# A change to a kernel

A Trainium2 kernel in raw Bass. Each change is traced through the code before it is run; then its result is given, and at the end why.

## The inputs

From the reference program:

~~~python
D_MODEL = 1024
BATCH = 1
SEQ = 2048
DEPTH = 1
DEC_BATCH = 8
DEC_SEQ = 8
PAST_LEN = 16384
PAGE_SIZE = 128
PLE_DIM = 256
MIX_WIDTH = D_MODEL
POOL_WIDTH = MIX_WIDTH // 2
POOL_WINDOWS = (2, 4, 8, 16)
POOL_GROUPS = len(POOL_WINDOWS)
POOL_GROUP_DIM = POOL_WIDTH // POOL_GROUPS
POOL_BUF = max(POOL_WINDOWS) - 1
GLA_VDIM = MIX_WIDTH - POOL_WIDTH
GLA_HEADS = 4
GLA_HEAD_V = GLA_VDIM // GLA_HEADS
GLA_KDIM = GLA_VDIM // 2
GLA_HEAD_K = GLA_KDIM // GLA_HEADS
GLA_GATE_RANK = 16
GLA_GATE_NORMALIZER = 16.0
GLA_CHUNK = 64
D_FF = 2816
CONV_W = 3
CONV_BUF = CONV_W - 1
EPS = 1e-6
SPLIT_IDX = (
    POOL_WIDTH,
    POOL_WIDTH + GLA_KDIM,
    POOL_WIDTH + 2 * GLA_KDIM,
    POOL_WIDTH + 2 * GLA_KDIM + GLA_VDIM,
    POOL_WIDTH + 2 * GLA_KDIM + GLA_VDIM + GLA_GATE_RANK,
)
IN_PROJ_DIM = SPLIT_IDX[-1] + GLA_VDIM
kernel_name = "pool_gla_hybrid_decode_step"
_drawn_inputs = setup_inputs
def setup_inputs(seed: int = 0) -> dict:
    key = jax.random.key(seed)
    ks = list(jax.random.split(key, 32))
    ctr = [0]
    def nrm(shape, scale):
        kk = ks[ctr[0]]
        ctr[0] += 1
        return jax.random.normal(kk, shape, jnp.float32) * scale
    def gain(shape):
        return 1.0 + nrm(shape, 0.02)
    Ld = (DEPTH,)
    return {
        "x_prompt": nrm((BATCH, SEQ, D_MODEL), 1.0),
        "x_sample": nrm((DEC_BATCH, DEC_SEQ, D_MODEL), 1.0),
        "state_pool": nrm(Ld + (DEC_BATCH, POOL_BUF, POOL_WIDTH), 1.0),
        "state_gla": nrm(Ld + (DEC_BATCH, GLA_HEADS, GLA_HEAD_K, GLA_HEAD_V), 1.0),
        "state_conv": nrm(Ld + (DEC_BATCH, CONV_BUF, D_FF), 1.0),
        "p_prompt": nrm(Ld + (BATCH, SEQ, PLE_DIM), 1.0),
        "p_sample": nrm(Ld + (DEC_BATCH, DEC_SEQ, PLE_DIM), 1.0),
        "g_pre_mix": gain(Ld + (D_MODEL,)),
        "w_in": nrm(Ld + (D_MODEL, IN_PROJ_DIM), D_MODEL ** -0.5),
        "w_gk2": nrm(Ld + (GLA_GATE_RANK, GLA_KDIM), GLA_GATE_RANK ** -0.5),
        "b_gk2": nrm(Ld + (GLA_KDIM,), 0.02),
        "w_pool": nrm(Ld + (POOL_GROUPS, POOL_GROUP_DIM, POOL_GROUP_DIM), POOL_GROUP_DIM ** -0.5),
        "pool_scale": gain(Ld + (POOL_WIDTH,)),
        "gla_norm": gain(Ld + (GLA_HEAD_V,)),
        "w_o": nrm(Ld + (MIX_WIDTH, D_MODEL), MIX_WIDTH ** -0.5),
        "g_post_mix": gain(Ld + (D_MODEL,)),
        "g_pre_ffn": gain(Ld + (D_MODEL,)),
        "w_up": nrm(Ld + (D_MODEL, 2 * D_FF), D_MODEL ** -0.5),
        "w_conv": nrm(Ld + (CONV_W, D_FF), CONV_W ** -0.5),
        "b_conv": nrm(Ld + (D_FF,), 0.02),
        "w_down": nrm(Ld + (D_FF, D_MODEL), D_FF ** -0.5),
        "g_post_ffn": gain(Ld + (D_MODEL,)),
        "w_ple": nrm(Ld + (PLE_DIM, D_MODEL), PLE_DIM ** -0.5),
        "w_ple_gate": nrm(Ld + (D_MODEL, D_MODEL), D_MODEL ** -0.5),
    }
def setup_inputs(seed=0):
    import zlib
    import numpy as np
    out = dict(_drawn_inputs(seed))
    spreads = {}
    factors = {'b_gk2': 6.265,
     'pool_scale': 4.401,
     'gla_norm': 6.177,
     'g_post_mix': 3.602,
     'g_pre_ffn': 2.809,
     'b_conv': 5.246,
     'g_post_ffn': 4.94}
    for name, (base, spread) in spreads.items():
        noise = np.random.default_rng([zlib.crc32(name.encode()), seed]).standard_normal(out[name].shape)
        drawn = base * np.exp(spread * noise) if base else spread * noise
        out[name] = __import__('jax').numpy.asarray(drawn.astype(out[name].dtype))
    for name, factor in factors.items():
        out[name] = (out[name] * factor).astype(out[name].dtype)
    return out
~~~

## The kernel

This version passes the check below. Parts that the changes do not touch are left out, as marked.

~~~python
from contextlib import ExitStack
import itertools
import concourse.bass as bass
from concourse import mybir
F32 = mybir.dt.float32
F32R = mybir.dt.float32r
U8 = mybir.dt.uint8
ALU = mybir.AluOpType
ACT = mybir.ActivationFunctionType
P = 128
D = 1024
KD = D // P
# ... lines 13 to 18 left out
FF = 2816
NF = FF // P
# ... lines 21 to 24 left out
LEVELS = (64, 32, 16, 8, 4, 2, 1)
TILES = ((0, 256, NS), (256, 384, 0), (640, 384, 0), (1024, 384, 0), (1408, 384, 0), (1792, 256, 0))
NT = len(TILES)
LAST = NT - 1
TM = 384
# ... lines 30 to 35 left out
DOWN_PARTS = ((0, 8), (8, 7), (15, 7))
SLOTS = 4
GBANKS = 3
# ... lines 39 to 41 left out
Y_PIECES = (((0, 3), (3, 6), (6, 8)), ((0, 4), (4, 7), (7, 8)))
# ... lines 43 to 49 left out
def plan():
    units, outs, ticks = [], [], []
    def ple(t, s):
# ... lines 53 to 94 left out
    t, kind, m = unit
    return t == LAST and (kind == "in" and m % 2 == 1 or kind == "gate" and m >= 3)
UNITS, OUTS, TICKS = plan()
# ... lines 98 to 109 left out
class Signal:
    def __init__(self, sem, counts, step=1):
        self.sem, self.step, self.seen = sem, step, 0
        self.first = [sum(counts[:t]) for t in range(len(counts) + 1)]
    def did(self, instruction, t, j=0):
        assert self.seen == self.first[t] + j, (self.seen, self.first, t, j)
        self.seen += 1
        instruction.then_inc(self.sem, self.step)
# ... lines 118 to 121 left out
    def at(self, t, j=0):
        assert t >= 0
        return self.sem, (self.first[t] + j + 1) * self.step
# ... lines 125 to 127 left out
    def did(self, instruction):
        self.n += 1
        instruction.then_inc(self.sem, 1)
    def now(self):
        return self.sem, self.n
def hybrid_layer(nc, x_feat, p_feat, z_feat, g_feat, state_gla, packed,
# ... lines 134 to 136 left out
    with ctx:
        base = [nc.sbuf_base + 31 & ~31]
        top = nc.sbuf_usable_end
        def region(words):
            o = base[0]
            base[0] += (4 * words + 31) // 32 * 32
            assert base[0] <= top, (base[0], top)
            return o
        def at(name, shape, offset, dtype=F32):
            return nc.alloc_sbuf_tensor_at(name, shape, dtype, offset=offset)
        def own(name, shape, dtype=F32):
            n = mybir.dt.size(dtype)
            for s in shape[1:]:
                n *= s
            return at(name, shape, region((n + 3) // 4), dtype)
# ... lines 152 to 167 left out
        of_seq = own("of_seq", [NS, NSEQ])
        of_head = own("of_head", [P, 2])
        first_rows = own("first_rows", [P, P])
        pair_rows = own("pair_rows", [P, P], F32R)
        second_row = own("second_row", [P, 1])
        eps = own("eps", [P, 1])
        const = own("const", [P, C_ALL])
        edge = own("edge", [P, POOLG, 16])
        z_past = own("z_past", [P, POOLG, 16])
        g_past = own("g_past", [P, 2, NF])
        g_state = own("g_state", [P, NSEQ, 2, NF])
        g_tail = own("g_tail", [P, NSEQ, 2, NF])
        S = own("S", [P, 4, 2, P])
        gains = const[:, C_GAINS:C_GAINS + 32].rearrange("p (m k) -> p m k", k=KD)
        taps = const[:, C_TAPS:C_TAPS + 3 * NF].rearrange("p (m k) -> p m k", k=NF)
        bias_conv = const[:, C_BCONV:C_BCONV + NF]
# ... lines 184 to 189 left out
        slot_at = [region(KD * P) for _ in range(SLOTS)]
        stage = [at(f"stage{s}", [P, KD, P], slot_at[s]) for s in range(SLOTS)]
        w_lo = [at(f"w_lo{s}", [P, KD, P], slot_at[s], F32R) for s in range(SLOTS)]
        hi_at = [region(KD * P) for _ in range(SLOTS)]
        w_hi = [at(f"w_hi{s}", [P, KD, P], hi_at[s], F32R) for s in range(SLOTS)]
        w_whole = [at(f"w_whole{s}", [P, KD, P], hi_at[s]) for s in range(SLOTS)]
# ... lines 196 to 208 stand in the diff
        xg_lo = mixer.put("xg_lo", [P, KD, TM], F32R)
        kT = mixer.put("kT", [P, 2, TM])
        qT = mixer.put("qT", [P, 2, TM])
# ... lines 212 to 224 left out
        after = Space(opnd_at, 2 * 2 * TM + 2 * 2 * CM * 64)
        win = [after.put(f"win{g}", [P, ZM]) for g in range(POOLG)]
        ple = at("ple", [P, 4, TM], v_at)
# ... lines 228 to 231 left out
        first = Space(xg_at, 2 * KD * TM)
        kd_m = first.put("kd_m", [NS, NSEQ, 2 * P])
        z_in = first.put("z_in", [P, NSEQ * HIST * POOLG])
        z_state = first.put("z_state", [P, NSEQ * HIST * POOLG])
        A_s = first.put("A_s", [NS, 2, 2, NS])
        down_at = region(KD * TM)
        ffn_out = at("ffn_out", [P, KD, TM], down_at)
# ... lines 239 to 242 left out
        yf = [conv.put(f"yf{n}", [P, TM]) for n in range(2)]
# ... lines 244 to 263 left out
        sq = at("sq", [P, 2, TM], sq_at)
# ... lines 265 to 270 left out
        total = own("total", [P, TM])
# ... lines 272 to 277 left out
        G = [ctx.enter_context(nc.psum_tensor(f"G{n}", [P, 512], F32)) for n in range(GBANKS)]
        X = [ctx.enter_context(nc.psum_tensor(f"X{n}", [P, 512], F32)) for n in range(8 - GBANKS)]
        def sem(name):
            return ctx.enter_context(nc.semaphore(name))
        def signal(name, counts=1, step=1):
            return Signal(sem(name), [counts] * NT if isinstance(counts, int) else counts, step)
        per_chunk = [chunks(t) for t in range(NT)]
        built, const_loaded, tables_loaded = sem("built"), sem("const_loaded"), sem("tables_loaded")
        landed = [sem(f"landed{s}") for s in range(SLOTS)]
        kept = [sem(f"kept{s}") for s in range(SLOTS)]
        hi_made, lo_made, ticks = sem("hi_made"), sem("lo_made"), sem("ticks")
        emptied = [sem(f"emptied{b}") for b in range(GBANKS)]
# ... lines 290 to 299 left out
        gk_abs_read, gk_logged, gk_min_made = signal("gk_abs_read"), signal("gk_logged"), signal("gk_min_made")
        cum_made = signal("cum_made", 2)
        qk_made, diag_made, diag_taken = signal("qk_made"), signal("diag_made"), signal("diag_taken")
        gap_made, decayed, operands = signal("gap_made", 7), signal("decayed", 7), signal("operands", 7)
        scored, taken = signal("scored", 7), signal("taken", 7)
        opnd_cleared = signal("opnd_cleared", 4)
        kd_gap_made, kd_decayed, cum_decayed = signal("kd_gap_made"), signal("kd_decayed"), signal("cum_decayed")
        kd_made, qb_made, kd_turned, kd_copied = signal("kd_made"), signal("qb_made"), signal("kd_turned"), signal("kd_copied")
        state_summed, state_made = signal("state_summed", per_chunk), signal("state_made", per_chunk)
        chunk_out, chunk_copied = signal("chunk_out", per_chunk), signal("chunk_copied", per_chunk)
# ... lines 310 to 312 left out
        out_squared, heads_summed, heads_rooted = signal("out_squared"), signal("heads_summed"), signal("heads_rooted")
        heads_spread = signal("heads_spread")
        rms_high_made, rms_rows_made = signal("rms_high_made", [0, 0] + [1] * (LAST - 1)), signal("rms_rows_made", [0, 0] + [1] * (LAST - 1))
        head_scaled, heads_gated = signal("head_scaled", HEADS), signal("heads_gated")
        pool_scaled, folds_made = sem("pool_scaled"), sem("folds_made")
        pool_hi_made, pool_lo_made = signal("pool_hi_made", POOLG), signal("pool_lo_made", POOLG)
        head_hi_made, head_lo_made = signal("head_hi_made", HEADS), signal("head_lo_made", HEADS)
        windows_made, z_saved = signal("windows_made", POOLG), signal("z_saved")
        u_made = signal("u_made", POOLG)
        o_squared, o_added, o_summed, o_rooted = signal("o_squared", KD), signal("o_added", KD - 1), signal("o_summed"), signal("o_rooted")
        mixed_made, x_mixed = signal("mixed_made", KD), signal("x_mixed", KD)
        f_hi_made, f_lo_made = signal("f_hi_made", KD), signal("f_lo_made", KD)
        f_squared, f_added, f_summed, f_rooted = signal("f_squared", KD), signal("f_added", [0] + [KD - 1] * LAST), signal("f_summed", [0] + [1] * LAST), signal("f_rooted")
        first_f_taken = sem("first_f_taken")
        past_put, past_saved = signal("past_put", NF), signal("past_saved", NF)
# ... lines 328 to 333 stand in the diff
        xg_hi_made, xg_lo_made = signal("xg_hi_made", KD), signal("xg_lo_made", KD)
        p_hi_made, p_lo_made = signal("p_hi_made"), signal("p_lo_made")
        gated, y_added = signal("gated", KD), signal("y_added", KD)
        def width(t):
            return TILES[t][1] + TILES[t][2]
# ... lines 339 to 359 left out
        def out_bank(name):
            n = OUT_NO[name]
            return n % GBANKS, n // GBANKS
        def evacuated(name):
            bank, before = out_bank(name)
            return emptied[bank], before + 1
# ... lines 366 to 378 left out
        def tick(name):
            return ticks, TICK_NO[name] + 1
# ... lines 381 to 389 left out
        def _(sp):
# ... lines 391 to 398 left out
            def keep_los(n):
                for k in range(keep_next[0], n + 1):
                    if FOLDED[k]:
                        sp.wait_ge(hi_made, HIS_MADE[k])
                        sp.dma_start(kept_hi[UNITS[k][2]], exact(w_hi[k % SLOTS][:, :, :])).then_inc(kept[k % SLOTS], 16)
                    if KEEP_LO[k]:
                        sp.wait_ge(lo_made, LOS_MADE[k])
                        sp.dma_start(kept_lo[KEPT_NO[UNITS[k][1:]]], exact(w_lo[k % SLOTS][:, :, :])).then_inc(
                            kept[k % SLOTS], 16)
                keep_next[0] = n + 1
            def load_unit(n):
                unit = UNITS[n]
                if n >= SLOTS:
                    keep_los(n - SLOTS + 1)
                    sp.wait_ge(*end_tick(UNITS[n - SLOTS]))
                    if KEEP_LO[n - SLOTS]:
                        sp.wait_ge(*keeping(n - SLOTS))
                if LOADS_BOTH[n]:
                    s = n % SLOTS
                    sp.dma_start(exact(w_hi[s][:, :, :]), kept_hi[unit[2]]).then_inc(landed[s], 16)
                    sp.dma_start(exact(w_lo[s][:, :, :]), kept_lo[KEPT_NO[unit[1:]]]).then_inc(landed[s], 16)
                    return
                if LOADS_LO[n]:
                    s = n % SLOTS
                    sp.dma_start(w_whole[s][:, :, :], source(unit)).then_inc(landed[s], 16)
                    sp.dma_start(exact(w_lo[s][:, :, :]), kept_lo[KEPT_NO[unit[1:]]]).then_inc(landed[s], 16)
# ... lines 425 to 428 left out
                sp.dma_start(dst, source(unit)).then_inc(landed[n % SLOTS], 16)
# ... lines 430 to 433 left out
            def store_y(t, a):
                first, last = Y_PIECES[t == LAST][a]
# ... lines 436 to 454 left out
            for n in range(SLOTS, len(UNITS)):
# ... lines 456 to 479 left out
                if (kind, m) == ("down", 10) and t == 0:
                    sp.wait_ge(*past_saved.at(0, NF - 1))
                    sp.dma_start(conv_sample[:, :, :, :], g_tail[:, :, :, :]).then_inc(others_stored, 16)
                if (kind, m) == ("down", 16) and t == LAST:
# ... lines 484 to 490 left out
                    sp.wait_ge(*past_saved.at(LAST, NF - 1))
# ... lines 492 to 499 left out
        def _(pool):
# ... lines 501 to 551 left out
            for t in range(NT):
                np_, zw = prompt(t), 16 + prompt(t) + (24 * NSEQ if small(t) else 0)
                if t:
                    pool.wait_ge(*tick((t - 1, "down", 3 * KD - 1)))
# ... lines 556 to 568 left out
                for g, w in enumerate(WINDOWS):
                    pool.wait_ge(*evacuated((t, "in", 8 + g)))
# ... lines 571 to 591 left out
                for f in range(NF):
# ... lines 593 to 596 left out
                    else:
                        pool.wait_ge(*f_lo_made.at(t, KD - 1))
                        if t:
                            pool.wait_ge(*past_saved.at(t - 1, NF - 1))
# ... lines 601 to 606 left out
                    pool.wait_ge(*evacuated((t, "up", 2 * f)))
# ... lines 608 to 612 left out
        def _(act):
# ... lines 614 to 619 left out
            def one_hi(n):
                if n < len(UNITS) and FOLDED[n]:
# ... lines 622 to 624 left out
                    act.wait_ge(folds_made, UNITS[n][2] + 1)
                    act.activation(w_hi[s][:, 0:POOLG, :].rearrange("p k c -> p (k c)"), X[fold_bank(n)][:, :],
                                   ACT.Copy).then_inc(hi_made, 1)
                elif n < len(UNITS) and not NATIVE[n] and not LOADS_BOTH[n]:
# ... lines 629 to 631 left out
                    act.activation(w_hi[s][:, 0:parts, :], whole[:, 0:parts, :], ACT.Copy).then_inc(hi_made, 1)
# ... lines 633 to 637 left out
            def square(src, ring, start, t, m, squared, added):
                if m >= 3:
                    act.wait_ge(*added.at(t, m - 3))
                out = ring[:, m % 2, :] if m else start
                squared.did(act.activation(out[:, 0:width(t)], src[:, 0:width(t)], ACT.Square), t, m)
# ... lines 643 to 681 left out
            def evacuate_in(t, m):
# ... lines 683 to 686 left out
                b, _n = out_bank((t, "in", m))
                w, np_ = width(t), prompt(t)
                act.wait_ge(*tick((t, "in", m)))
# ... lines 690 to 700 left out
                last.then_inc(emptied[b], 1)
# ... lines 702 to 712 left out
            def copy_v(t, c):
                b, _n = out_bank((t, "v", c))
                rows = P if c < chunks(t) else NS
                act.wait_ge(*tick((t, "v", c)))
                act.activation(v_tok[0:rows, c, :], G[b][0:rows, :], ACT.Copy).then_inc(emptied[b], 1)
# ... lines 718 to 725 left out
            def copy_out(t, c):
                first = 0 if c % 2 else 3
# ... lines 728 to 746 left out
            def pool_split(t, g):
                act.wait_ge(*u_made.at(t, g))
                act.wait_ge(*tick((t, "in", 15)))
                last = act.activation(h_hi[:, g, 0:prompt(t)], win[g][:, 16:16 + prompt(t)], ACT.Copy)
                if small(t):
                    last = act.activation(h_hi[:, g, prompt(t):width(t)].rearrange("p (s t) -> p s t", t=SLEN),
                                          of_samples(win[g], t)[:, :, 16:24], ACT.Copy)
# ... lines 754 to 757 left out
            def head_split(t, h):
                act.wait_ge(*head_scaled.at(t, h))
                head_hi_made.did(act.activation(h_hi[:, 4 + h, 0:width(t)], outT[:, h, 0:width(t)], ACT.Copy), t, h)
            def evacuate_o(t, m):
                b, _n = out_bank((t, "o", m))
                act.wait_ge(*tick((t, "o", m)))
                square(G[b], sq, total, t, m, o_squared, o_added)
                act.activation(mixed[:, m, 0:width(t)], G[b][:, 0:width(t)], ACT.Copy).then_inc(emptied[b], 1)
# ... lines 766 to 768 left out
            def f_split(t, m):
                w = width(t)
                act.wait_ge(*x_mixed.at(t, m))
                f_hi_made.did(act.activation(h_hi[:, m, 0:w], xr[t % 2][:, m, 0:w], ACT.Copy, scale=gains[:, 2, m:m + 1]), t, m)
            def f_square(t, m):
                square(xr[t % 2][:, m, :], sq, total, t, m, f_squared, f_added)
# ... lines 775 to 787 stand in the diff
                    last = act.activation(c[:, np_:w].rearrange("p (s t) -> p s t", t=SLEN), xs[:, :, 2:10],
                                          ACT.Identity, scale=tap, bias=bias)
                tap2_made.did(last, t, f)
                if f == 0:
                    act.preload_act_table(ACT.Gelu_apprx_tanh)
# ... lines 793 to 799 stand in the diff
                y_hi_made.did(act.activation(y_hi[:, f, 0:width(t)], yf[f % 2][:, 0:width(t)], ACT.Copy), t, f)
            def evacuate_down(t, m):
                b, _n = out_bank((t, "down", m))
                act.wait_ge(*tick((t, "down", 3 * m + 2)))
# ... lines 804 to 811 stand in the diff
            def x_split(t, m):
                act.wait_ge(*x_done.at(t, m))
# ... lines 814 to 820 stand in the diff
                act.wait_ge(*tick((t, "ple", m)))
                if t < LAST and 4 <= m < KD - 1:
                    act.wait_ge(*gated.at(t, m - 4))
                act.activation(ple_block(t, m)[:, 0:width(t)], G[b][:, 0:width(t)], ACT.Copy).then_inc(emptied[b], 1)
            def evacuate_gate(t, m):
                b, _n = out_bank((t, "gate", m))
                act.wait_ge(*tick((t, "gate", m)))
                if m >= 2:
                    act.wait_ge(*y_added.at(t, m - 2))
                act.activation(sig[:, m % 2, 0:width(t)], G[b][:, 0:width(t)], ACT.Sigmoid).then_inc(emptied[b], 1)
            def finish(n):
                t, kind, m = UNITS[n]
                if kind == "in":
                    evacuate_in(t, m)
                elif kind == "o":
# ... lines 836 to 841 stand in the diff
            for m in range(KD):
                square_x(0, m)
            act.wait_ge(built, 4)
            root_x(0)
# ... lines 846 to 852 left out
            for n, (t, kind, m) in enumerate(UNITS):
# ... lines 854 to 859 left out
                rounds_last = kind == "ple" or (kind, m) == ("gate", 0) and t < LAST or (kind, m, t) == ("o", 0, 0)
# ... lines 861 to 917 left out
                if (kind, m) == ("ple", 1) and t < LAST:
# ... lines 919 to 927 left out
                if kind == "up":
                    f = m // 2
                    if m == 0:
                        if t == 0:
                            root_o(t)
                            make_hi(n + 3)
                            for k in range(KD):
                                f_split(t, k)
                                first_square(xr[0][:, k, :], sq, total, k, f_squared, first_f_taken)
                        else:
                            act.preload_act_table_set(LN_EXP)
                        root_f(t)
                    if m % 2:
# ... lines 941 to 946 stand in the diff
                        act.preload_act_table_set(LN_EXP)
                    if t < LAST:
                        if 1 <= m <= KD:
# ... lines 950 to 961 left out
                    elif m == 2:
                        p_split(t)
                if t == LAST and kind == "ple":
# ... lines 965 to 977 left out
        def _(dve):
# ... lines 979 to 1011 left out
            def add_d(t, m):
                add_square(t, m, total, sq, d_squared, d_added)
# ... lines 1014 to 1068 left out
            def make_qk(t):
                w = width(t)
                for m in range(4):
                    dve.wait_ge(*evacuated((t, "in", m)))
# ... lines 1073 to 1159 left out
            def make_u(t, g):
# ... lines 1161 to 1163 left out
                first = 16
                if t == 0:
                    chain(dve.tensor_tensor(x[:, 16:32], x[:, 16:32], edge[:, g, :], ALU.mult))
                    dve.tensor_tensor(x[:, 16:32], x[:, 16:32], z[:, 16:32], ALU.subtract)
                    first = 32
# ... lines 1169 to 1174 left out
            def scale_pool_rows():
                dve.wait_ge(tables_loaded, 16)
                dve.tensor_tensor(w_pool, w_pool, scale_pool.unsqueeze(2).broadcast_to([P, POOLG, P]),
                                  ALU.mult).then_inc(pool_scaled, 1)
# ... lines 1179 to 1188 left out
            def gate_heads(t):
                w = width(t)
                dve.wait_ge(*out_squared.at(t))
                for h in range(HEADS):
                    dve.wait_ge(*evacuated((t, "in", 12 + h)))
# ... lines 1194 to 1233 left out
            def gate_scale(t, f):
                x, np_, w = gx[f % 2], prompt(t), width(t)
                b, _n = out_bank((t, "up", 2 * f))
                dve.wait_ge(*tick((t, "up", 2 * f)))
# ... lines 1238 to 1243 left out
                last = dve.tensor_tensor(x[:, 2:2 + np_], G[b][:, 0:np_], rms_up[:, 0:np_], ALU.mult)
                if small(t):
                    xs = x[:, 2 + np_:2 + np_ + 10 * NSEQ].rearrange("p (s t) -> p s t", t=10)
                    last = dve.tensor_tensor(xs[:, :, 2:10], G[b][:, np_:w].rearrange("p (s t) -> p s t", t=SLEN),
                                             rms_up[:, np_:w].rearrange("p (s t) -> p s t", t=SLEN), ALU.mult)
                last.then_inc(emptied[b], 1)
            def add_taps(t, f):
                x, c, np_, w = gx[f % 2], cg[f % 2], prompt(t), width(t)
                for k in (1, 0):
                    dve.wait_ge(*(tap2_made if k else tap1_made).at(t, f))
                    tap = taps[:, k, f:f + 1]
                    last = dve.scalar_tensor_tensor(c[:, 0:np_], x[:, k:k + np_], tap, c[:, 0:np_], ALU.mult, ALU.add)
                    if small(t):
                        xs = x[:, 2 + np_:2 + np_ + 10 * NSEQ].rearrange("p (s t) -> p s t", t=10)[:, :, k:k + SLEN]
                        cs = c[:, np_:w].rearrange("p (s t) -> p s t", t=SLEN)
                        last = dve.scalar_tensor_tensor(cs, xs, tap, cs, ALU.mult, ALU.add)
                    (tap1_made if k else tap0_made).did(last, t, f)
            def gate_up(t, f):
                c, w = cg[f % 2], width(t)
                b, _n = out_bank((t, "up", 2 * f + 1))
                dve.wait_ge(*gelu_made.at(t, f))
# ... lines 1265 to 1275 stand in the diff
                w = width(t)
                x = ffn_out[:, m, 0:w]
                dve.wait_ge(*d_rooted.at(t))
                ffn_made.did(dve.scalar_tensor_tensor(x, x, gains[:, 3, m:m + 1], rms[:, 0:w], ALU.mult, ALU.mult), t, m)
            def add_ffn(t, m):
                x = xr[t % 2][:, m, 0:width(t)]
                dve.wait_ge(*ffn_made.at(t, m))
                x_done.did(dve.tensor_tensor(x, x, ffn_out[:, m, 0:width(t)], ALU.add), t, m)
            def add_two_ffn(t, m):
                x, two = xr[t % 2][:, m:m + 2, 0:width(t)], slice(m, m + 2)
                dve.wait_ge(*ffn_made.at(t, m + 1))
                x_done.did_two(dve.tensor_tensor(x, x, ffn_out[:, two, 0:width(t)], ALU.add), t, m)
# ... lines 1288 to 1303 left out
            def gate(t, m):
                w = width(t)
                x = sig[:, m % 2, 0:w]
                dve.wait_ge(*evacuated((t, "gate", m)))
# ... lines 1308 to 1322 left out
            for n, (t, kind, m) in enumerate(UNITS):
# ... lines 1324 to 1397 left out
                if kind == "up":
# ... lines 1399 to 1419 left out
                    elif m:
                        gate_up(t, f - 1)
                if kind == "down":
                    if m == 0:
# ... lines 1424 to 1430 stand in the diff
                            add_x(t + 1, m - 1)
                        if m == 9:
                            low_of_x(t + 1)
                        if m in (11, 12):
# ... lines 1435 to 1442 left out
                        if m in (16, 17, 18):
                            h_rest(t + 1, 2 * m - 30)
                            h_rest(t + 1, 2 * m - 29)
                    elif m == 2:
# ... lines 1447 to 1452 stand in the diff
                        for k in range(2):
                            norm_ffn(t, k)
                            add_ffn(t, k)
                        for k in range(2, KD, 2):
# ... lines 1457 to 1465 left out
        def _(pe):
            readers = [()] * (8 - GBANKS)
            def take(bank, *read):
                for r in readers[bank]:
                    pe.wait_ge(*r)
# ... lines 1471 to 1476 stand in the diff
                w = width(t)
                pe.matmul(ps[:, 0:w], l_hi, r_hi[:, 0:w], start=start, stop=False)
                pe.matmul(ps[:, 0:w], l_lo, r_hi[:, 0:w], start=False, stop=False)
                return pe.matmul(ps[:, 0:w], l_hi, r_lo[:, 0:w], start=False, stop=stop)
            def open_bank(name):
                bank, before = out_bank(name)
                if before:
                    pe.wait_ge(emptied[bank], before)
                return G[bank]
# ... lines 1486 to 1511 left out
            def scores(t, n):
                nc_, np_ = chunks(t), prompt(t)
                first, keys = 2 * (n % 2), P - LEVELS[n] if LEVELS[n] >= 16 else P
# ... lines 1515 to 1555 left out
            def sum_state(t, c):
                take(c, state_made.at(t, c))
                pe.wait_ge(*kd_copied.at(t))
                pe.wait_ge(*evacuated((t, "v", c)))
# ... lines 1560 to 1564 left out
            def out_chunk(t, c):
                first = 0 if c % 2 else 3
                for b in range(2):
                    take(first + b, chunk_copied.at(t, c))
                pe.wait_ge(*evacuated((t, "v", c)))
# ... lines 1570 to 1587 left out
            def out_small(d):
                np_ = prompt(0)
                if d == 0:
                    for b in range(2):
                        take(3 + b, (small_copied, 1))
                    pe.wait_ge(*evacuated((0, "v", chunks(0))))
# ... lines 1594 to 1661 left out
            def sum_f(t):
                take(3, f_rooted.at(t))
                pe.wait_ge(*f_added.at(t, KD - 2))
                f_summed.did(ones_sum(X[3], total, t), t)
            def sum_d(t):
                take(4, d_rooted.at(t))
                pe.wait_ge(*d_added.at(t, KD - 2))
                d_summed.did(ones_sum(X[4], total, t), t)
            def halves_ready(n):
                if NATIVE[n]:
                    pe.wait_ge(*landing(n))
                elif LOADS_BOTH[n]:
                    pe.wait_ge(*landing(n))
                elif LOADS_LO[n]:
                    pe.wait_ge(hi_made, HIS_MADE[n])
                else:
                    pe.wait_ge(lo_made, LOS_MADE[n])
            def whole_unit(n, hi, lo, ready=None):
                t, kind, m = UNITS[n]
                s = n % SLOTS
                halves_ready(n)
                ps = open_bank((t, kind, m))
                for k in range(KD):
                    if kind == "o" and FOLDED[n + 2] and k == (KD - 1 if m == 2 else 2):
                        fold(n + 2)
                    if ready:
                        pe.wait_ge(*ready(t, k))
# ... lines 1689 to 1694 stand in the diff
                for _ in range(count):
                    pe.matmul(ps[:, 0:P], ones[:, :], ones[:, :], start=True, stop=True)
            def units_by_block(first, count, hi, lo, ready, lag=0, meanwhile=None, warm=0):
                t = UNITS[first][0]
                banks = [G[out_bank(UNITS[n])[0]] for n in range(first, first + count)]
                open_bank(UNITS[first])
                keep_warm(banks[0], warm)
                for step in range(KD + lag):
# ... lines 1703 to 1706 left out
                    for n, ps in enumerate(banks):
                        s = (first + n) % SLOTS
                        k = step - lag if n == count - 1 else step
                        if k == 0:
                            open_bank(UNITS[first + n])
                            halves_ready(first + n)
                        if 0 <= k < KD:
                            last = product(ps, t, w_hi[s][:, k, :], w_lo[s][:, k, :], hi[:, k, :], lo[:, k, :],
                                           k == 0, k == KD - 1)
                            if k == KD - 1:
                                last.then_inc(ticks, 1)
            def values(n, banks):
                t, kind, m = UNITS[n]
                s = n % SLOTS
                hi, lo = (w[s].rearrange("p (k c) d -> p k (c d)", k=2) for w in (w_hi, w_lo))
                halves_ready(n)
                for c in range(pieces(t)):
# ... lines 1724 to 1726 left out
                    ps = banks[c][0:some.stop - some.start, :]
# ... lines 1728 to 1731 left out
                    if m == 7:
                        last.then_inc(ticks, 1)
                if m < 7:
                    last.then_inc(ticks, 1)
            def native_by_block(first, count, operand, ready):
                t = UNITS[first][0]
                for k in range(KD):
                    pe.wait_ge(*ready.at(t, k))
                    for n in range(first, first + count):
                        if k == 0:
                            open_bank(UNITS[n])
                            halves_ready(n)
                        ps = G[out_bank(UNITS[n])[0]][:, 0:width(t)]
                        last = pe.matmul(ps, stage[n % SLOTS][:, k, :], operand[:, k, 0:width(t)],
                                         start=k == 0, stop=k == KD - 1)
                        if k == KD - 1:
                            last.then_inc(ticks, 1)
            def ple_out(n, q):
                t, kind, half = UNITS[n]
                s = n % SLOTS
                if q == 0:
                    halves_ready(n)
                    pe.wait_ge(*p_lo_made.at(t))
                ps = open_bank((t, "ple", 4 * half + q))
                for k in range(2):
                    last = product(ps, t, w_hi[s][:, 4 * k + q, :], w_lo[s][:, 4 * k + q, :], p_hi[:, k, :], p_lo[:, k, :],
                                   k == 0, k == 1)
                last.then_inc(ticks, 1)
            def down_part(n):
                t, kind, m = UNITS[n]
                s = n % SLOTS
                first, parts = DOWN_PARTS[m % 3]
                halves_ready(n)
                name = (t, "down", m // 3)
                ps = G[out_bank(name)[0]] if m % 3 else open_bank(name)
# ... lines 1767 to 1774 stand in the diff
            pe.wait_ge(built, 3)
            sum_x(0)
            units_by_block(0, 2, h_hi, h_lo, h_lo_made.at, 2, warm=20)
# ... lines 1778 to 1781 left out
            for n, (t, kind, m) in enumerate(UNITS):
                if kind == "in" and FOLDED[n + 2]:
                    fold(n + 2)
                if kind == "in":
                    if 4 <= m < 8:
                        values(n, v_banks)
                    elif t or m >= 2:
                        whole_unit(n, h_hi, h_lo, None if m else h_lo_made.at)
# ... lines 1790 to 1808 left out
                elif kind == "ple":
# ... lines 1810 to 1817 left out
                elif kind == "gate":
# ... lines 1819 to 1825 left out
                elif kind == "o":
                    if t == 0 and m == 0:
                        units_by_block(n, 2, h_hi, h_lo, mix_lo_made, 0, lambda k: fold(n + 3) if k == 5 else None)
                    elif t or m > 1:
                        whole_unit(n, h_hi, h_lo, None if m else mix_lo_made)
                    if t == 0 and m in (0, 2):
                        sum_small_states(m // 2)
                elif kind == "up":
                    if m == 0 and t == 0:
                        sum_small_states(2)
# ... lines 1836 to 1841 stand in the diff
                        sum_f(t)
                else:
                    down_part(n)
                    if t < LAST:
# ... lines 1846 to 1853 left out
_OUTS = [(D * (SEQ + NS),), (P, POOLG, 16), (1, 1, HEADS, KDIM, VDIM), (P, 2, NF),
         (P, NSEQ * HIST * POOLG), (1, NSEQ, HEADS, KDIM, VDIM), (P, NSEQ, 2, NF)]
def kernel(**inputs):
# ... lines 1857 to 1859 left out
    def units(w, cols, width=P):
# ... lines 1861 to 1870 left out
    def by_tokens(tiles):
        rows, begin = [], 0
        for p0, np_, ns in TILES:
            end = begin + D * (np_ + ns)
# ... lines 1875 to 1894 left out
    for first, name in ((C_GAINS, "g_pre_mix"), (C_GAINS + 8, "g_post_mix"), (C_GAINS + 16, "g_pre_ffn"),
                        (C_GAINS + 24, "g_post_ffn"), (C_TAPS, "w_conv"), (C_BCONV, "b_conv"), (C_SCALE, "pool_scale"),
                        (C_BGK, "b_gk2"), (C_GHEAD, "gla_norm")):
# ... lines 1898 to 1925 left out
~~~

## The check

Each version is built for the chip and then run in the instruction-level simulator with its race detector on. The run must end, and the outputs must be finite and agree with the reference within bounds. A version can fail by a data race, a semaphore race, a deadlock, NaN or inf, wrong values, a read of memory that it has not written, or a refusal by the build. The simulator fills memory that was never written with NaN and refuses most reads of bytes that still belong to an earlier tile.

## Change 1, to the kernel above

~~~diff
--- before.py
+++ after.py
@@ -196,13 +196,14 @@
         xr_at = [region(KD * TM) for _ in range(2)]
         xr = [at(f"xr{n}", [P, KD, TM], xr_at[n]) for n in range(2)]
         S_s = at("S_s", [P, NSEQ, 2, P], xr_at[1])
-        h_hi = own("h_hi", [P, KD, TM], F32R)
-        h_at = region(KD * TM)
-        h_lo = at("h_lo", [P, KD, TM], h_at, F32R)
+        h_both_at = region(2 * KD * TM)
+        h_at = h_both_at + 4 * KD * TM
+        h_both = at("h_both", [P, 2, KD, TM], h_both_at, F32R)
+        h_hi, h_lo = h_both[:, 0, :, :], h_both[:, 1, :, :]
         h_full = at("h_full", [P, KD, TM], h_at)
         y_at = region(2 * NF * TM)
-        y_hi = at("y_hi", [P, NF, TM], y_at, F32R)
-        y_lo = at("y_lo", [P, NF, TM], y_at + 4 * NF * TM, F32R)
+        y_both = at("y_both", [P, 2, NF, TM], y_at, F32R)
+        y_hi, y_lo = y_both[:, 0, :, :], y_both[:, 1, :, :]
         mixer = Space(y_at, 2 * NF * TM)
         xg_at = mixer.next
         xg_hi = mixer.put("xg_hi", [P, KD, TM], F32R)
@@ -328,6 +329,8 @@
         tap2_made, tap1_made, tap0_made = signal("tap2_made", NF), signal("tap1_made", NF), signal("tap0_made", NF)
         gelu_made, gelu_scaled = signal("gelu_made", NF), signal("gelu_scaled", NF)
         y_hi_made, y_lo_made = signal("y_hi_made", NF), signal("y_lo_made", NF)
+        up_copied, up_gated = signal("up_copied", [0] * LAST + [NF]), signal("up_gated", [0] * LAST + [NF])
+        d_copied = signal("d_copied", [0] * LAST + [KD])
         d_squared, d_added, d_summed, d_rooted = signal("d_squared", KD), signal("d_added", KD - 1), signal("d_summed"), signal("d_rooted")
         ffn_made = signal("ffn_made", KD)
         x_done = signal("x_done", KD)
@@ -775,13 +778,15 @@
             def root_f(t):
                 act.wait_ge(*f_summed.at(t) if t else (first_f_taken, KD))
                 f_rooted.did(root(rms_up, X[3 if t else 4], t), t)
+            def y_ready(t, f):
+                return up_gated.at(t, f) if t == LAST else evacuated((t, "up", 2 * f + 1))
             def conv_gelu(t, f):
                 x, c, np_, w = gx[f % 2], cg[f % 2], prompt(t), width(t)
                 tap, bias = taps[:, 2, f:f + 1], bias_conv[:, f:f + 1]
                 act.wait_ge(*evacuated((t, "up", 2 * f)))
                 act.wait_ge(*past_put.at(t, f))
                 if f >= 2:
-                    act.wait_ge(*evacuated((t, "up", 2 * f - 3)))
+                    act.wait_ge(*y_ready(t, f - 2))
                 last = act.activation(c[:, 0:np_], x[:, 2:2 + np_], ACT.Identity, scale=tap, bias=bias)
                 if small(t):
                     xs = x[:, 2 + np_:2 + np_ + 10 * NSEQ].rearrange("p (s t) -> p s t", t=10)
@@ -793,7 +798,7 @@
                 act.wait_ge(*tap0_made.at(t, f))
                 gelu_made.did(act.activation(c[:, 0:w], c[:, 0:w], ACT.Gelu_apprx_tanh), t, f)
             def y_split(t, f):
-                act.wait_ge(*evacuated((t, "up", 2 * f + 1)))
+                act.wait_ge(*y_ready(t, f))
                 if t == 0 and f == 0:
                     act.wait_ge(others_stored, 16)
                     act.wait_ge(small_summed, NSEQ)
@@ -804,8 +809,20 @@
                 if m == 0:
                     act.wait_ge(*past_saved.at(t, NF - 1))
                     act.wait_ge(*y_lo_made.at(t, NF - 1))
+                if t == LAST:
+                    d_copied.did(act.activation(ffn_out[:, m, 0:width(t)], G[b][:, 0:width(t)], ACT.Copy), t, m)
+                    return
                 square(G[b], sq, total, t, m, d_squared, d_added)
                 act.activation(ffn_out[:, m, 0:width(t)], G[b][:, 0:width(t)], ACT.Copy).then_inc(emptied[b], 1)
+            def square_joined(m):
+                act.wait_ge(*evacuated((LAST, "down", m)))
+                square(ffn_out[:, m, :], sq, total, LAST, m, d_squared, d_added)
+            def copy_up(f):
+                b, _n = out_bank((LAST, "up", 2 * f + 1))
+                act.wait_ge(*tick((LAST, "up", 2 * f + 1)))
+                if f >= 2:
+                    act.wait_ge(*y_lo_made.at(LAST, f - 2))
+                up_copied.did(act.activation(yf[f % 2][:, 0:width(LAST)], G[b][:, 0:width(LAST)], ACT.Copy), LAST, f)
             def root_d(t):
                 act.wait_ge(*d_summed.at(t))
                 d_rooted.did(root(rms, X[4], t), t)
@@ -814,7 +831,7 @@
                 xg_hi_made.did(act.activation(xg_hi[:, m, 0:width(t)], xr[t % 2][:, m, 0:width(t)], ACT.Copy), t, m)
             def p_split(t):
                 act.wait_ge(*p_loaded.at(t))
-                act.wait_ge(*evacuated((t, "up", 2 * NF - 1)))
+                act.wait_ge(*y_ready(t, NF - 1))
                 p_hi_made.did(act.activation(p_hi[:, :, 0:width(t)], p_in[:, :, 0:width(t)], ACT.Copy), t)
             def evacuate_ple(t, m):
                 b, _n = out_bank((t, "ple", m))
@@ -836,6 +853,8 @@
                     evacuate_o(t, m)
                 elif kind == "gate":
                     evacuate_gate(t, m)
+                elif kind == "up" and t == LAST and m % 2:
+                    copy_up(m // 2)
                 elif kind == "down" and m % 3 == 2:
                     evacuate_down(t, m // 3)
             act.preload_act_table_set(LN_EXP)
@@ -941,6 +960,10 @@
                         conv_gelu(t, f)
                     elif m:
                         y_split(t, f - 1)
+                if t == LAST and kind == "down" and m % 3 == 1 and m > 1:
+                    square_joined(m // 3 - 1)
+                if (t, kind, m) == (LAST, "ple", 0):
+                    square_joined(KD - 1)
                 if kind == "down":
                     if m == 0:
                         y_split(t, NF - 1)
@@ -1265,11 +1288,26 @@
                 gelu_scaled.did(dve.tensor_tensor(c[:, 0:w], c[:, 0:w], rms_up[:, 0:w], ALU.mult), t, f)
                 dve.wait_ge(*gelu_scaled.at(t, f))
                 dve.wait_ge(*tick((t, "up", 2 * f + 1)))
+                if t == LAST:
+                    y = yf[f % 2][:, 0:w]
+                    dve.wait_ge(*up_copied.at(t, f))
+                    join(y, b, w)
+                    dve.wait_ge(*evacuated((t, "up", 2 * f + 1)))
+                    up_gated.did(dve.tensor_tensor(y, c[:, 0:w], y, ALU.mult), t, f)
+                    return
                 dve.tensor_tensor(yf[f % 2][:, 0:w], c[:, 0:w], G[b][:, 0:w], ALU.mult).then_inc(emptied[b], 1)
+            def join(out, b, w):
+                dve.tensor_tensor(out, out, G[b][:, w:2 * w], ALU.add).then_inc(emptied[b], 1)
+            def y_ready(t, f):
+                return up_gated.at(t, f) if t == LAST else evacuated((t, "up", 2 * f + 1))
+            def join_down(t, m):
+                b, _n = out_bank((t, "down", m))
+                dve.wait_ge(*d_copied.at(t, m))
+                join(ffn_out[:, m, 0:width(t)], b, width(t))
             def y_rest(t, f):
                 w = width(t)
                 dve.wait_ge(*y_hi_made.at(t, f))
-                dve.wait_ge(*evacuated((t, "up", 2 * f + 1)))
+                dve.wait_ge(*y_ready(t, f))
                 y_lo_made.did(dve.tensor_tensor(y_lo[:, f, 0:w], yf[f % 2][:, 0:w], exact(y_hi[:, f, 0:w]),
                                                 ALU.subtract), t, f)
             def norm_ffn(t, m):
@@ -1424,7 +1462,12 @@
                         gate_up(t, NF - 1)
                     if m == 1:
                         y_rest(t, NF - 1)
-                    if m % 3 == 0 and m >= 6:
+                    if t == LAST:
+                        if m % 3 == 0 and m:
+                            join_down(t, m // 3 - 1)
+                        if m % 3 == 1 and m >= 6:
+                            add_d(t, m // 3 - 1)
+                    elif m % 3 == 0 and m >= 6:
                         add_d(t, m // 3 - 1)
                     if t < LAST:
                         if 2 <= m <= KD:
@@ -1447,6 +1490,7 @@
                         p_rest(t)
                 if t == LAST and kind == "ple":
                     if m == 0:
+                        join_down(t, KD - 1)
                         add_d(t, KD - 1)
                     else:
                         make_lo(n + 2)
@@ -1471,6 +1515,15 @@
                 readers[bank] = read
             def turn(out, in_, n=P):
                 return pe.transpose(out, in_, ident[0:n, 0:n])
+            def wide_product(ps, t, l_hi, l_lo, r_both, first, last):
+                w = width(t)
+                both = ps[:, 0:2 * w].rearrange("p (a c) -> p a c", a=2)
+                if first:
+                    pe.matmul(both, l_hi, r_both, start=True, stop=False)
+                end = pe.matmul(ps[:, 0:w], l_lo, r_both[:, 0, :], start=False, stop=last and first)
+                if not first:
+                    end = pe.matmul(both, l_hi, r_both, start=False, stop=last)
+                return end
             def ones_sum(ps, src, t, start=True, stop=True):
                 return pe.matmul(ps[:, 0:width(t)], ones[:, :], src[:, 0:width(t)], start=start, stop=stop)
             def product(ps, t, l_hi, l_lo, r_hi, r_lo, start, stop):
@@ -1689,6 +1742,15 @@
                     last = product(ps, t, w_hi[s][:, k, :], w_lo[s][:, k, :], hi[:, k, :], lo[:, k, :], k == 0, k == KD - 1)
                     if k == KD - 1:
                         last.then_inc(ticks, 1)
+            def wide_unit(n):
+                t, kind, m = UNITS[n]
+                s = n % SLOTS
+                halves_ready(n)
+                ps = open_bank((t, kind, m))
+                for k in range(KD):
+                    last = wide_product(ps, t, w_hi[s][:, k, :], w_lo[s][:, k, :], h_both[:, :, k, 0:width(t)],
+                                        k == 0, k == KD - 1)
+                last.then_inc(ticks, 1)
             def mix_lo_made(t, k):
                 return pool_lo_made.at(t, k) if k < POOLG else head_lo_made.at(t, k - POOLG)
             def keep_warm(ps, count):
@@ -1767,8 +1829,12 @@
                 for k in range(parts):
                     if m < 3:
                         pe.wait_ge(*y_lo_made.at(t, first + k))
-                    last = product(ps, t, w_hi[s][:, k, :], w_lo[s][:, k, :], y_hi[:, first + k, :], y_lo[:, first + k, :],
-                                   first + k == 0, first + k == NF - 1)
+                    if t == LAST:
+                        last = wide_product(ps, t, w_hi[s][:, k, :], w_lo[s][:, k, :], y_both[:, :, first + k, 0:width(t)],
+                                            first + k == 0, first + k == NF - 1)
+                    else:
+                        last = product(ps, t, w_hi[s][:, k, :], w_lo[s][:, k, :], y_hi[:, first + k, :],
+                                       y_lo[:, first + k, :], first + k == 0, first + k == NF - 1)
                 last.then_inc(ticks, 1)
             pe.wait_ge(built, 1)
             keep_warm(G[0], 28)
@@ -1836,6 +1902,8 @@
                         sum_o(t)
                         sum_small_states(3)
                         units_by_block(n, 3, h_hi, h_lo, f_lo_made.at, 5, first_f_block, warm=10)
+                    elif t == LAST and m % 2:
+                        wide_unit(n)
                     elif t or m > 2:
                         whole_unit(n, h_hi, h_lo, None if m else f_lo_made.at)
                     if m == 0 and t:
~~~

### Trace

1. The hunks, in order.
- SBUF: `h_hi`/`h_lo` become halves of `h_both`, and `y_hi`/`y_lo` halves of `y_both`.
- Signals: `up_copied`, `up_gated` (22 in LAST) and `d_copied` (8 in LAST).
- ACT: `y_ready` replaces some `evacuated` waits. New are `square_joined` and `copy_up`. LAST `evacuate_down` copies only.
- DVE: `gate_up` gains a join and a multiply for LAST. `join_down` is new, and LAST `add_d` moves to down units 7, 10, … 22.
- PE: `wide_product` serves odd up units and all down units of LAST, in banks `G[b]`.

2. Addresses. `region(2 * KD * TM)` reserves 2·8·384·4 = 24576 bytes. `h_at` = base + 4·8·384 = base + 12288, exactly where index 1 of `h_both` starts. So `h_full` still covers `h_lo`. `y_both` index 1 starts at 4·22·384 = 33792 bytes, the old `y_lo` offset. Since 12288 is a multiple of 32, the total does not grow. The printed uses index `h_hi[:, m, 0:w]`, which a view with three remaining dims accepts. No space or aliasing fault.

3. Is the wide operand legal? LAST has `TILES[5] = (1792, 256, 0)`, so w = 256 and 2w = 512. The output `ps[:, 0:512]` seen as [P, 2, 256] is 2048 bytes, one whole bank. The moving operand is [P, 2, 256] with partitions in dim 0 and a row step along the partition: 8·384 elements for h, 22·384 = 8448 for y. Both fit 16 bits and stay inside the tensor's row. The Trainium skill's PSUM and tensor engine pages allow 512 fp32 output columns and 512 moving columns. Legal.

4. Does the accumulation come out right? At k=0, `both` with start=True clears and writes all 512 columns, then `l_lo` with `r_both[:, 0, :]` adds into columns 0:256. At k=1 the lo product comes first, then `both` adds to all 512. At k=7 (up), or first+k=21 (down), the final `both` carries stop=True and the tick. Columns 0:256 hold hi·hi + lo·hi, and columns 256:512 hold hi·lo. For down parts (0,8), (8,7), (15,7), only k=0 of the first part has first=True, and the last is index 15+6 = 21. Nothing else opens the bank between parts. The same three products as before are present once the halves are added.

5. Could the two readers of a bank collide? `copy_up` waits the tick, reads `G[b][:, 0:256]` and increments `up_copied`. `gate_up` waits `up_copied` and then joins from `G[b][:, w:2 * w]`. The join increments `emptied[b]` once, replacing the multiply's increment. Down: `d_copied` orders ACT's read before `join_down`, whose join replaces ACT's increment. PE reopens only after `pe.wait_ge(emptied[bank], before)`. So each tenancy gives one increment, and increments from different engines on one `emptied[b]` are ordered through PE's reopening. No bank conflict and no semaphore race.

6. `yf` traffic. f=0 writes `yf[0]`, f=1 `yf[1]`, and f=2 writes `yf[0]` after `y_lo_made.at(LAST, 0)`. That signal follows `y_hi_made` 0, so both readers are finished. f=21 waits for 19. The join updates `y` in place. The multiply waits `evacuated`, which is the join's own increment, closing the same-engine read-after-write. `y_split` and `y_rest` wait `up_gated`. Is the earlier write for f=0 safe against other tenants of the conv space? `copy_up(0)` waits tick (LAST, up, 1), and PE reached it only after `f_lo_made` for all k in unit 0, behind all of `x_mixed` and behind the previous tile's work. Tile 4's last `yf` reads were closed by `y_lo_made.at(t, NF - 1)` in `evacuate_down`. The declaration of `conv` is left out, so the exact overlap cannot be named.

7. `cg` reuse. `conv_gelu(f)` writes `cg[f % 2]` after `y_ready(f - 2)`, that is `up_gated`, incremented by the multiply that reads c. The join's `emptied` alone does not show the multiply done, since the join now fires earlier; the replaced wait covers it. `p_split` likewise waits `up_gated` 21.

8. Up-phase deadlock? DVE runs `gate_up(f-1)` at unit 2f. ACT's `copy_up(f)` in `finish` needs tick 2f+1 and `y_lo_made` f-2. PE's unit 2f+1 takes the bank of unit 2f-2, emptied by `gate_scale(f-1)`, which is earlier DVE work. The tail places `y_rest(NF-1)` one unit after `gate_up(NF-1)`, so `y_rest(f-2)` belongs at unit 2f-1, whose inputs come from ACT units up to 2f-1. Nothing points forward. For f=21, `gate_up` runs at down 0, `y_split` at down 0 and `y_rest` at down 1.

9. Down phase. `evacuate_down(0)` at unit 2 waits `y_lo_made` 21 (DVE unit 1). `join_down(0)` is at DVE unit 3, `square_joined(0)` at ACT unit 4, and join 1 at unit 6. `square_joined(1)` and `add_d(1)` are at unit 7. A middle one: join 3 at unit 12, square 3 at ACT 13 after `added.at(t, 0)`, which is `add_d(1)` at DVE 7. Last: join 6 at 21, square and add 6 at 22, and join 7, square 7 and add 7 at ple 0. Squares number 8, joins 8 and adds 7, matching KD, KD and KD-1. The `Signal.did` assertions see consecutive indices.

10. Is there a cycle at ple 0? PE's third ple output takes the bank of down 7, now emptied by `join_down(7)`. That needs only `d_copied` 7 from unit 23. `sum_d` needs `add_d(7)`, which needs `square_joined(7)` on ACT. ACT calls this before the printed `if t == LAST and kind == "ple"` block, and `finish` has no ple branch. Lines 861 to 917 and 1810 to 1817 are left out, so the exact place of `sum_d` is not visible. The printed order shows no cycle.

11. Later readers of `ffn_out`. `square_joined(m)` waits `evacuated`, so it reads joined values. `norm_ffn` waits `d_rooted`, which follows every square through `d_added` and `d_summed`, so its in-place write is ordered after ACT's reads and after the joins. ACT writes `total` for m=0 later than before, after `f_rooted`. The joins read PSUM and SBUF on DVE with one PSUM input, which the Trainium skill's PSUM page permits.

12. Weighing: no fault is found. The riskiest new access is the in-place join and multiply on `yf` with the early bank release. `up_copied`, the wait on `evacuated((t, "up", 2 * f + 1))` and `up_gated` close it. The remaining doubt is in the left-out ple ordering and any left-out wait that still means the old multiply. The forecast is a pass.

Verdict before the run: it passes the check (chance of passing: 82 in 100).

### Result

The version passed the check. It also gave the right result on a Trainium2 chip.

## Why change 1 passed

A near version read memory that it had not written, or went out of bounds:

~~~text
RuntimeError: Attempt to read data for sbuf tensor h_both_87 (id: 44) accessed memory that's potentially conflicting with
  - h_hi_86 (line 146, 
~~~

From that version to this one:

~~~diff
--- before.py
+++ after.py
@@ -197,14 +197,12 @@
         xr = [at(f"xr{n}", [P, KD, TM], xr_at[n]) for n in range(2)]
         S_s = at("S_s", [P, NSEQ, 2, P], xr_at[1])
-        h_hi_at = region(2 * KD * TM)
-        h_at = h_hi_at + 4 * KD * TM
-        h_hi = at("h_hi", [P, KD, TM], h_hi_at, F32R)
-        h_both = at("h_both", [P, 2, KD, TM], h_hi_at, F32R)
-        h_lo = at("h_lo", [P, KD, TM], h_at, F32R)
+        h_both_at = region(2 * KD * TM)
+        h_at = h_both_at + 4 * KD * TM
+        h_both = at("h_both", [P, 2, KD, TM], h_both_at, F32R)
+        h_hi, h_lo = h_both[:, 0, :, :], h_both[:, 1, :, :]
         h_full = at("h_full", [P, KD, TM], h_at)
         y_at = region(2 * NF * TM)
-        y_hi = at("y_hi", [P, NF, TM], y_at, F32R)
-        y_lo = at("y_lo", [P, NF, TM], y_at + 4 * NF * TM, F32R)
         y_both = at("y_both", [P, 2, NF, TM], y_at, F32R)
+        y_hi, y_lo = y_both[:, 0, :, :], y_both[:, 1, :, :]
         mixer = Space(y_at, 2 * NF * TM)
         xg_at = mixer.next
~~~

`wide_product` reads hi and lo as one moving operand, `h_both[:, :, k, 0:width(t)]`. ACT writes the hi half through `h_hi`, for example in `f_split`. Here `h_hi, h_lo = h_both[:, 0, :, :], h_both[:, 1, :, :]` makes both names views of the one tensor, so those bytes are written and read as `h_both`. `y_hi, y_lo` are made views of `y_both` in the same way.

The near version had the same addresses but declared `h_hi`, `h_both` and `h_lo` by three separate `at(...)` calls. Its run refused the read of `h_both_87` as potentially conflicting with `h_hi_86`. The rule comes from the message and the stated check: most reads are refused where the bytes still belong to another tensor, although the values there would be the right ones. The `y_both` read would likely have met the same refusal; the cut message does not show it.

The rest holds too. With w = 256, `ps[:, 0:2 * w]` is 512 fp32, one 2 KiB bank, within the skill's limit. `start=True` stands only on the first wide matmul, which covers all 512 columns. ACT's copy and DVE's join are ordered by `up_copied` or `d_copied`, and the join alone increments `emptied[b]`. `y_ready` points the later readers at `up_gated`, after the multiply.

The trace in hindsight. The forecast was right. Steps 3 to 7 and 9 close the bank width, accumulation, bank handover, `yf`, `cg` and the counts of 8 joins, 8 squares and 7 adds.

Step 2 is where the near version broke. Step 1 says the names become halves of one tensor, and step 2 recounts 12288 and 33792 bytes correctly, but it tests only addresses and indexing. Equal addresses held in the near version as well, so its "No space or aliasing fault" lacks the deciding reason: the bytes are written and read under one tensor.

Step 6 rested on the left-out conv space, step 8 on an inferred place for `y_rest`, and step 10 on the left-out place of `sum_d`. The pass settles these for the run made, as well as step 12's doubt over a left-out wait.

To carry over. When a matmul starts to read two buffers as one operand, check that their writers write through views of the very tensor it reads; this simulator refused the read through one tensor of bytes that another tensor at the same addresses still held.
